# A change to a kernel

A Trainium2 kernel in raw Bass. Each change is traced through the code before it is run; then its result is given, and at the end why.

## The inputs

From the reference program:

~~~python
D_MODEL = 1024
BATCH = 1
SEQ = 512
DEPTH = 2
N_A_LAYERS = DEPTH // 2
N_B_LAYERS = DEPTH - N_A_LAYERS
CHUNK = 128
GMLP_WIDTH = 2 * D_MODEL
GMLP_GROUPS = 16
GMLP_GROUP_DIM = GMLP_WIDTH // GMLP_GROUPS
N_HEADS = 16
HEAD_DIM = D_MODEL // N_HEADS
Q_BLOCK = 128
FFN_HIDDEN = -(-8 * D_MODEL // (3 * 256)) * 256
EPS = 1e-6
DEPTH_2 = 1
D_PLE = 256
M_HEADS = 4
M_QK = 128
M_V = 256
M_WIDTH = M_HEADS * M_V
M_CHUNK = 64
CONV_W = 4
A_HEADS = 8
A_DH = 64
A_WIDTH = A_HEADS * A_DH
IDX_HEADS = 8
IDX_DH = 64
TOPK_MAX = 256
REL_BUCKETS = 32
REL_MAX_DIST = 128
D_MIX = M_WIDTH + A_WIDTH
PROJ_SIZES = [
    M_HEADS * M_QK,
    M_HEADS * M_QK,
    M_WIDTH,
    M_WIDTH,
    M_WIDTH,
    2 * M_HEADS,
    A_WIDTH,
    A_WIDTH,
    A_WIDTH,
    A_WIDTH,
    IDX_HEADS * IDX_DH,
    IDX_DH,
    IDX_HEADS,
]
PROJ_TOTAL = int(sum(PROJ_SIZES))
SPLIT_POINTS = [int(v) for v in np.cumsum(PROJ_SIZES)[:-1]]
_drawn_inputs = setup_inputs
def setup_inputs(seed=0):
    out = dict(first_inputs(seed))
    for name, value in second_inputs(seed + 1).items():
        if name != "x":
            out[name + "_2"] = value
    return out
def setup_inputs(seed=0):
    import zlib
    import numpy as np
    out = dict(_drawn_inputs(seed))
    spreads = {}
    factors = {'pre_mix_g': 2.991,
     'post_ffn_g': 2.735,
     'a_b_in': 8.0,
     'a_ln_g': 8.0,
     'a_ln_b': 48.082,
     'kv_ada_b': 7.92,
     'kv_norm_g': 3.852,
     'k_norm_g': 8.0,
     'b_q_norm_g': 6.575,
     'rel_bias_2': 3.218,
     'm_norm_2': 3.551}
    for name, (base, spread) in spreads.items():
        noise = np.random.default_rng([zlib.crc32(name.encode()), seed]).standard_normal(out[name].shape)
        drawn = base * np.exp(spread * noise) if base else spread * noise
        out[name] = __import__('jax').numpy.asarray(drawn.astype(out[name].dtype))
    for name, factor in factors.items():
        out[name] = (out[name] * factor).astype(out[name].dtype)
    return out
~~~

## The kernel

This version passes the check below. Parts that the changes do not touch are left out, as marked.

~~~python
from contextlib import ExitStack
import numpy as np
import concourse.bass as bass
from concourse import mybir
from concourse.alu_op_type import AluOpType as ALU
F32 = mybir.dt.float32
F32R = mybir.dt.float32r
ACT = mybir.ActivationFunctionType
ds = bass.ds
P = 128
T = 512
NB = T // P
D = 1024
DC = D // P
GW = 2 * D
GC = GW // P
F = 2816
FC = F // P
# ... lines 19 to 27 left out
COLS = 256
KU = 4
RING = 4
REL_BUCKETS, REL_MAX_DIST = 32, 128
# ... lines 32 to 39 stand in the diff
UROW = 640
O_MQ, O_MV, O_MO, O_MZ = 0, 1024, 2048, 3072
O_IF, O_AQ, O_AV, O_AZ, O_IXQ, O_IXK, O_IXW = 4096, 4104, 5128, 5640, 6152, 6664, 6728
def distance_buckets():
# ... lines 44 to 46 left out
    scale = np.float32(np.log(REL_MAX_DIST / exact))
    large = exact + (np.log(ratio) / scale * np.float32(REL_BUCKETS - exact)).astype(np.int32)
# ... lines 49 to 56 stand in the diff
        self.kchunks = [kchunks, second or kchunks]
# ... lines 58 to 65 stand in the diff
    Stage("ixq", 1, DC, "act"), Stage("mqk", 2, DC, "act"), Stage("mv", 2, DC, "act", True),
    Stage("aqk", 2, DC, "act"), Stage("av", 1, DC, "act", True),
    Stage("mo", 2, DC, "act"), Stage("mz", 2, DC, "act"), Stage("az", 1, DC, "act"),
    Stage("mix_out", 2, 12, "dve", True), Stage("ple", 4, DC, "dve", True, second=DPLE // P),
]
# ... lines 71 to 78 stand in the diff
        assert unit % RING == 0 and group % 2 == 0
    return {s.name: s for s in STAGES}
def build_program(nc, io):
    S = number_stages()
    ctx = ExitStack()
    with ctx:
        def sem(name):
            return ctx.enter_context(nc.semaphore(name))
        base = 16512
        cursor = [base]
        def place(name, shape, dt=F32, at=None):
            size = int(np.prod(shape[1:])) * 4
            if at is None:
                at = cursor[0]
                cursor[0] += (size + 31) // 32 * 32
            return nc.alloc_sbuf_tensor_at(name, shape, dt, offset=at)
        K = 1024
        ring_at = cursor[0]
        raw = place("raw", [P, RING, KU, COLS])
        w_lo = place("w_lo", [P, RING, KU, COLS], F32R, at=ring_at)
        w_hi = place("w_hi", [P, RING, KU, COLS], F32R)
        x_tok = place("x_tok", [P, NB, D])
        h_at = cursor[0]
        hh = place("hh", [P, DC, T], F32R)
        hl = place("hl", [P, DC, T], F32R)
        y_h = place("y_h", [P, NB, D], at=h_at)
# ... lines 105 to 107 left out
        ones = place("ones", [P, P])
        head_ones = place("head_ones", [P, P])
        par_a = place("par_a", [P, 112])
        par_b = place("par_b", [P, 112])
        par_c = place("par_c", [P, 80])
        mod = place("mod", [P, 112])
# ... lines 114 to 116 left out
        scol = place("scol", [P, 8])
        bcol = place("bcol", [P, 8])
        c_act = place("c_act", [P, 8])
# ... lines 120 to 124 left out
        stat_at = cursor[0]
        stats = place("stats", [P, NB, 8, 6])
        m_stat = place("m_stat", [P, 5, MH, NB], at=stat_at)
# ... lines 128 to 133 stand in the diff
        ada_acc = place("ada_acc", [P, 2, COLS])
        iw = place("iw", [P, NB, IH])
# ... lines 136 to 143 left out
        rowinv = place("rowinv", [P, 2, NB])
        sel = place("sel", [MH, MH, P])
# ... lines 146 to 152 stand in the diff
        v = place("v", [P, NB, GW], at=ph + 32 * K)
        ada_first = place("ada_first", [P, ADA_PE, DC, COLS], at=ph)
        ada_next = place("ada_next", [P, ADA_SETUP - ADA_PE, DC, COLS], at=ph + 32 * K)
        ada_setup = place("ada_setup", [P, ADA_PAIRS - ADA_PE, COLS], at=ph + 82 * K)
        x_first = place("x_first", [P, DC, T], at=ph + 16 * K)
        ws_raw = place("ws_raw", [P, 16, P], at=ph + 48 * K)
        y_mlp = place("y_mlp", [P, NB, D], at=ph + 32 * K)
        ws_t = place("ws_t", [P, 16, P], at=ph + 64 * K)
        b_in = place("b_in", [P, GW], at=ph + 72 * K)
# ... lines 162 to 164 left out
        act_hi = place("act_hi", [P, FC, T], F32R, at=ph)
# ... lines 166 to 220 left out
        ms = ctx.enter_context(nc.psum_tensor("ms", [P, T], F32))
        ada_ps = ctx.enter_context(nc.psum_tensor("ada_ps", [P, T], F32))
# ... lines 223 to 229 stand in the diff
        ada_next_in = [sem(f"ada_next_in{s}") for s in range(ADA_SETUP - ADA_PE)]
        ada_landed = [sem("ada_landed0"), sem("ada_landed1")]
        c_in, c_ps, ada_setup_ready, kept_ready = sem("c_in"), sem("c_ps"), sem("ada_setup_ready"), sem("kept_ready")
        xstd_ready, xinv_ready, xn_dve, xn_act = (sem(n) for n in ("xstd_ready", "xinv_ready", "xn_dve", "xn_act"))
        par_in, x_landed, ws_in, b_in_in, q_bias_in, gates_in = (sem(n) for n in (
            "par_in", "x_landed", "ws_in", "b_in_in", "q_bias_in", "gates_in"))
        wf_in, fox_nd_out, xw_in, one_hot_in, rel_u_out, p_landed = (sem(n) for n in (
            "wf_in", "fox_nd_out", "xw_in", "one_hot_in", "rel_u_out", "p_landed"))
        stored, consts, par_t, par_ok, c_ok, xt_ps = (sem(n) for n in (
            "stored", "consts", "par_t", "par_ok", "c_ok", "xt_ps"))
        x_ready, ada_used, ada_ready, ada_sum, ada_col, sq_ready = (sem(n) for n in (
            "x_ready", "ada_used", "ada_ready", "ada_sum", "ada_col", "sq_ready"))
        sum_ready, std_ready, t_ready, h_hi, h_ready = (sem(n) for n in (
            "sum_ready", "std_ready", "t_ready", "h_hi", "h_ready"))
        sg_ready, a_hi, act_ready, ws_masked, wst_ps, wst_ready = (sem(n) for n in (
            "sg_ready", "a_hi", "act_ready", "ws_masked", "wst_ps", "wst_ready"))
        v_added, v_gelu, ln_moments, ln_std, v_norm, r_ps = (sem(n) for n in (
            "v_added", "v_gelu", "ln_moments", "ln_std", "v_norm", "r_ps"))
        r_read, mix_ps, mix_read, hsq_ready, hs_ps, hstd = (sem(n) for n in (
# ... lines 249 to 269 left out
        fx.update(q=q_fox, k=k_fox, v=v_fox, pairs=NH // 2, toeplitz=False, qz_free=(f_ps, 1), mb_free=None)
        dx.update(q=aq, k=ak, v=av, pairs=AH // 2, toeplitz=True, qz_free=(mt_ps, 1), mb_free=(m_s_ready, MH + 1))
        block = ctx.enter_context(nc.Block())
        def times(eng, n, body, unroll=False):
            if n <= 1 or unroll:
                for i in range(n):
                    body(i)
            else:
                with eng.Fori(0, n) as i:
                    body(i)
        def unit_no(st, i, j, x):
            return st.unit0 + i * st.per_body + (len(st.units[0]) if j else 0) + x
# ... lines 282 to 284 left out
        def load_unit(sp, st, src, i, j, x):
            n, s, (k0, nk) = unit_no(st, i, j, x), slot_of(st, i, j, x), st.units[j][x]
            sp.wait_ge(w_used, n + 1)
            for dst, ap in src(i, j, k0, nk, raw[:, s, 0:nk, :]):
                sp.dma_start(dst, ap).then_inc(landed[s], 16)
# ... lines 290 to 294 left out
        src_of = {}
# ... lines 296 to 311 left out
        for name, c0 in (("ixq", O_IXQ), ("mqk", O_MQ), ("mv", O_MV), ("aqk", O_AQ), ("av", O_AV), ("mo", O_MO),
                         ("mz", O_MZ), ("az", O_AZ)):
# ... lines 314 to 319 left out
        for st in STAGES:
            st.dmas = 2 if st.name.startswith("gu") else 1
        total = 0
        for st in STAGES:
            st.landed0 = total
            total += 16 * st.dmas * st.per_body * st.iters // RING
        def landed_value(st, i, j, x):
            at = (len(st.units[0]) if j else 0) + x
            if isinstance(i, int):
                rounds = (i * st.per_body + at) // RING
            else:
# ... lines 331 to 344 stand in the diff
                load_unit(sp, st, src_of[name], i, j, x)
        def load_stage(sp, name, ada=None, unroll=False, skip=0):
            st = S[name]
            def group(i, j):
                load_group(sp, name, i, j)
                if ada:
                    ada(i, j)
            def body(i):
                group(i, 0)
                group(i, 1)
            if skip % 2:
                group(skip // 2, 1)
            first = (skip + 1) // 2
            if unroll or st.iters - first <= 1 or st.per_body % RING:
                for i in range(first, st.iters):
                    body(i)
            else:
                with sp.Fori(first, st.iters) as i:
                    body(i)
        CH = {"h0": 0, "y": 8, "h1": 24, "hkv": 32, "h2": 40, "og": 48, "h3": 56, "h4": 64, "mix": 72, "xg": 84, "pt": 92}
# ... lines 365 to 387 left out
        def attention_sp(sp, a, source):
            def body(i):
                for e in range(2):
                    sp.wait_ge(a["mb_ready"], 2 * i + e + 1)
                    sp.dma_start(a["rb"][:, e, :], source(2 * i + e)).then_inc(a["rb_in"][e], 16)
            times(sp, a["pairs"], body, unroll=a["toeplitz"])
        def attention_pool(pool, a):
            pool.nop().then_inc(a["mb_ready"], 2)
            def body(i):
                for e in range(2):
                    h = 2 * i + e
                    pool.wait_ge(a["rb_in"][e], 16 * (i + 1))
                    pool.wait_ge(a["lg_ready"], 4 * h + 4)
                    if isinstance(h, int) and h == 1 and a["mb_free"]:
                        pool.wait_ge(*a["mb_free"])
                    for b in range(NB):
                        lo = (NB - 1 - b) * P if a["toeplitz"] else 0
                        last = pool.tensor_tensor(a["mb"][:, e, OFF[b]:OFF[b] + WIDTH[b]], a["rb"][:, e, lo:lo + WIDTH[b]],
                                                  a["mask"][:, OFF[b]:OFF[b] + WIDTH[b]], ALU.add)
                    last.then_inc(a["mb_ready"], 1)
# ... lines 408 to 415 left out
        def attention_act(act, a):
            act.nop().then_inc(a["pt_act"], 1)
            def stage(i):
                act.wait_ge(a["s_ps"], 8 * i + 1)
                for e in range(2):
                    half = slice(64 * e, 64 * e + 64)
# ... lines 422 to 439 left out
            def step(i, e):
# ... lines 441 to 455 left out
        def attention_pe(pe, a):
# ... lines 457 to 495 left out
            def step(i, e):
# ... lines 497 to 504 left out
        def attention_dve(dve, a):
# ... lines 506 to 533 left out
            def step(i, e):
# ... lines 535 to 543 left out
        def lead(eng, name, split, epilogue, following, unroll=False):
            st = S[name]
            def body(i):
                split(eng, st, i, 1)
                epilogue(st, i, 0)
                split(eng, st, i + 1, 0)
                epilogue(st, i, 1)
            times(eng, st.iters - 1, body, unroll or st.per_body % RING != 0)
            split(eng, st, st.iters - 1, 1)
            epilogue(st, st.iters - 1, 0)
            if following:
                split(eng, S[following], 0, 0)
            epilogue(st, st.iters - 1, 1)
# ... lines 557 to 564 left out
        def split_hi(act, st, i, j, units=slice(None)):
            for x, (_, nk) in list(enumerate(st.units[j]))[units]:
# ... lines 567 to 578 stand in the diff
            return acc[:, j]
        def sums_tok(j):
            return acc[:, j].rearrange("p a (b n) -> p (a b) n", b=2)
        @block.sync
        def _(sp):
            sp.dma_start(c_row[:], io["c"][0].rearrange("(k p) -> k p", p=P)).then_inc(c_in, 16)
            def whole_step(dst, s, landed_sem):
                sp.dma_start(dst, ada_w[0][:, COLS * s:COLS * (s + 1)].rearrange("(k p) n -> p k n", p=P)).then_inc(landed_sem, 16)
# ... lines 587 to 599 left out
            sp.wait_ge(ada_ready, ADA_SETUP - ADA_PAIRS)
            sp.dma_start(ws_raw[:], io["a_w_s"][0].rearrange("g t s -> t g s")).then_inc(ws_in, 16)
            sp.dma_start(b_in[:], io["a_b_in"][0:1, GW:2 * GW].broadcast_to([P, GW])).then_inc(b_in_in, 16)
# ... lines 603 to 607 left out
            def par(dst, src, s):
                sp.dma_start(dst, src).then_inc(s, 16)
            par(kvbf[:], io["kv_b_f"].rearrange("(h a) -> h a", a=1), gates_in)
# ... lines 611 to 636 stand in the diff
            for name in ("v", "q", "gate"):
                load_stage(sp, name)
# ... lines 639 to 655 left out
            sp.dma_start(io["rel_u"], row_u[:].unsqueeze(1).broadcast_to([AH, P, UROW])).then_inc(rel_u_out, 16)
# ... lines 657 to 673 left out
        def _(act):
# ... lines 675 to 677 left out
            def par(dst, src):
# ... lines 679 to 733 left out
            def epi_u(st, i, j):
                wait_sums(act, st, i, j)
                for m in range(2):
                    col = 4 * i + 2 * j + m
# ... lines 738 to 769 left out
            def gu_epilogue(st, i, j):
                wait_sums(act, st, i, j)
                act.wait_ge(acc_read["dve"], st.read0 + 2 * i + j + 1)
                act.activation(tmp[:, j, :], sums(j)[:, 0, :], ACT.Silu).then_inc(sg_ready, 1)
# ... lines 774 to 812 left out
            def v_epilogue(st, i, j):
                if (i, j) == (1, 1):
                    log_sigmoid(gl_f[:, 1, :], 1)
                tokens_epilogue(v_fox)(st, i, j)
                if (i, j) == (0, 0):
                    head_deviation(6)
# ... lines 819 to 954 left out
        def _(pool):
# ... lines 956 to 975 left out
            def lo_chunks(name, n, hi, lo, k0=0):
                for k in range(k0, k0 + n):
                    c = CH[name] + k
                    pool.wait_ge(h_hi, c + 1)
# ... lines 980 to 997 stand in the diff
                f = 2 * i + j
# ... lines 999 to 1005 stand in the diff
            pool.memset(fx["mask"][:], 0.0)
# ... lines 1007 to 1012 left out
            pool.tensor_tensor(wf_lo[:], wf_raw[:], wf_hi[:].bitcast(F32), ALU.subtract).then_inc(sw_split, 1)
# ... lines 1014 to 1023 left out
            pool.wait_ge(w_used, S["ixq"].unit0 + RING)
# ... lines 1025 to 1053 left out
        def _(pe):
# ... lines 1055 to 1059 left out
            def gemm(name, hi, lo, ready, ready0, after=None, unroll=False, second=None, before_chunk=None):
                st = S[name]
                before = STAGES[STAGES.index(st) - 1] if st.group0 else None
                def body(i):
                    for j in range(2):
                        pe.wait_ge(acc_read[st.reader], st.read0 + 2 * i + j + 1)
                        if before and before.reader != st.reader:
                            pe.wait_ge(acc_read[before.reader], before.read0 + before.groups + j + 1)
                        a_hi, a_lo, a_ready, a_ready0 = second if second and j else (hi, lo, ready, ready0)
# ... lines 1069 to 1075 stand in the diff
                                    before_chunk(i, j, k)
                                pe.wait_ge(a_ready, a_ready0 + k + 1)
                                if st.token_major:
                                    for b in range(NB):
                                        blk = slice(b * P, (b + 1) * P)
                                        wh, wl = w_hi[:, s, kk, :], w_lo[:, s, kk, :]
                                        ins = products(sums_tok(j)[:, b, :], ((a_hi[:, k, blk], wh), (a_hi[:, k, blk], wl), (a_lo[:, k, blk], wh)),
                                                       k == 0 and b % 2 == 0, k == kc - 1, True)
                                else:
                                    for m in range(2):
                                        col = slice(m * P, (m + 1) * P)
                                        wh, wl = w_hi[:, s, kk, col], w_lo[:, s, kk, col]
                                        ins = products(sums(j)[:, m, :], ((wh, a_hi[:, k, :]), (wh, a_lo[:, k, :]), (wl, a_hi[:, k, :])),
                                                       k == 0, k == kc - 1)
                            ins.then_inc(w_used, 1)
# ... lines 1091 to 1102 stand in the diff
                return ins
            def spread_gain(n):
# ... lines 1105 to 1108 left out
            def first_to_features():
                pe.wait_ge(diag_ready, 1)
                for k in range(DC):
                    if k >= len(XT_BANKS):
                        pe.wait_ge(kept_ready, k - len(XT_BANKS) + 1)
# ... lines 1114 to 1150 left out
            for s in range(ADA_PE, ADA_PAIRS):
                pe.wait_ge(ada_setup_ready, s - ADA_PE + 1)
# ... lines 1153 to 1160 stand in the diff
                    pe.wait_ge(wst_ready, q - 1)
                for n in range(4):
                    ins = pe.transpose(aux[:, q % 2, n * P:(n + 1) * P], ws_raw[:, 4 * q + n, :], ident[:])
                ins.then_inc(wst_ps, 1)
            for q in range(4):
                pe.wait_ge(wst_ready, 3 + q % 2 if q < 2 else 4)
                if q >= 2:
# ... lines 1168 to 1174 stand in the diff
            AHEAD = 4
            def mix_tokens(g):
# ... lines 1177 to 1184 left out
            def mixing_beside(i, j, k):
                if (i, j) == (0, 0) and k + AHEAD < GC:
# ... lines 1187 to 1197 stand in the diff
                        spread_gain(n)
                    if (i, j, k) == (0, 1, 0):
                        pe.wait_ge(gain_ready, n + 1)
# ... lines 1201 to 1209 stand in the diff
                for t in (c, c + 1):
                    pe.wait_ge(hsq_ready, t + 1)
# ... lines 1212 to 1259 left out
            def indexer_beside(i, j, k):
# ... lines 1261 to 1270 left out
                for n in range(n0, n0 + per_chunk if k >= DC - IX_CHUNKS else n0):
                    b, h = 1 + n // IH, n % IH
                    half = slice(64 * (h % 2), 64 * (h % 2) + 64)
# ... lines 1274 to 1343 left out
            def x_chunks(i, j):
                g = 2 * i + j
                for k in range(max(2 * g - 2, 0), 2 * g + (2 if g == S["mix_out"].groups - 1 else 0)):
                    pe.wait_ge(acc_read["dve"], S["mix_out"].read0 + k // 2 + 3)
                    if k >= 2:
                        pe.wait_ge(t_ready, CH["xg"] + k - 1)
# ... lines 1350 to 1352 left out
            gemm("mix_out", mix_hi, mix_lo, h_ready, CH["mix"], x_chunks, unroll=True,
                 before_chunk=mix_beside)
# ... lines 1355 to 1359 left out
            gemm("ple", hh, hl, h_ready, CH["xg"], second=(pt_hi, pt_lo, h_ready, CH["pt"]))
        @block.vector
# ... lines 1362 to 1374 stand in the diff
                        ins = dve.tensor_scalar(total, w[:, kk, :], c_act[:, 0:1], None, ALU.mult)
                    else:
                        if kk:
                            dve.drain()
                        ins = dve.scalar_tensor_tensor(total, w[:, kk, :], c_act[:, k0 + kk:k0 + kk + 1], total, ALU.mult, ALU.add)
                return ins
            def ada_finish(step, par, summed):
                dve.wait_ge(ada_sum, summed)
                dve.tensor_tensor(mod[:, ds(2 * step, 2)], ada_ps[:, 2 * par:2 * par + 2], par_a[:, ds(2 * step, 2)], ALU.add) \
                    .then_inc(ada_col, 1)
# ... lines 1385 to 1388 left out
            def free_tmp(c):
                if c >= 4:
                    dve.wait_ge(h_ready, c - 3)
# ... lines 1392 to 1400 stand in the diff
                        if kept_sem is not None:
                            dve.wait_ge(kept_sem, k + 1)
                    else:
                        src = XT_BANKS[k % len(XT_BANKS)]
                        dve.wait_ge(xt_ps, XT[name] + k + 1)
                    if keep:
                        dve.tensor_copy(x_kept[:, k, :], src)
                    dve.tensor_scalar(tmp[:, c % 4, :], src, col[:, k:k + 1], shift[:, k:k + 1] if shift is not None else None,
                                      ALU.mult, ALU.add if shift is not None else ALU.bypass).then_inc(t_ready, 1)
            def gain_diagonal(gain, gate_col):
                dve.tensor_tensor(bcol[:], gate_col, gain, ALU.mult)
                dve.drain()
                dve.tensor_tensor(gain_row[:].rearrange("p (k n) -> p k n", k=DC), ident[:].unsqueeze(1).broadcast_to([P, DC, P]),
                                  bcol[:].unsqueeze(2).broadcast_to([P, DC, P]), ALU.mult).then_inc(bdiag_ready, 1)
            def gain_copy(n):
                dve.wait_ge(gain_ps, n + 1)
                dve.tensor_copy(gain_row[:].rearrange("p (a t) -> p a t", a=2), sums(1)).then_inc(gain_ready, 1)
# ... lines 1418 to 1426 left out
            def product_group(n, g, y):
                cols = slice(g * COLS, (g + 1) * COLS)
                for half in range(2):
                    blocks = slice(2 * half, 2 * half + 2)
                    if half:
                        add_square_sums(n, g)
                    else:
                        dve.wait_ge(sq_ready, 8 * n + 2 * g + 1)
# ... lines 1435 to 1444 stand in the diff
                    ins = dve.reciprocal(small[:, 4 + 2 * half:6 + 2 * half], small[:, 2 * half:2 * half + 2])
                    if half:
                        ins.then_inc(xinv_ready, 1)
                    dve.drain()
                    dve.tensor_scalar(x_scaled[:, half, :], x_tok[:, half, :], small[:, 4 + half:5 + half], None, ALU.mult).then_inc(xn_dve, 1)
            dve.wait_ge(c_ok, 1)
            for s in range(ADA_PE, ADA_SETUP):
                if s == ADA_PE + 2:
                    inverse_deviation(0)
                    dve.tensor_tensor(inv_diag[:], ident[:].unsqueeze(1).broadcast_to([P, NB, P]),
                                      small[:, 4:8].unsqueeze(2).broadcast_to([P, NB, P]), ALU.mult).then_inc(diag_ready, 1)
# ... lines 1456 to 1461 left out
                dve.drain().then_inc(ada_setup_ready if s < ADA_PAIRS else ada_ready, 1)
            dve.wait_ge(ada_first_ps, 1)
            dve.tensor_tensor(mod[:, 0:2 * ADA_PAIRS], bank(0)[:, 0:2 * ADA_PAIRS], par_a[:, 0:2 * ADA_PAIRS], ALU.add)
            for s in range(ADA_PAIRS, ADA_SETUP):
# ... lines 1466 to 1476 stand in the diff
            dve.drain()
            dve.wait_ge(q_bias_in, 16)
            for q in range(4):
                dve.wait_ge(r_ps, q + 1)
                for n in range(4):
                    g = 4 * q + n
                    ins = dve.scalar_tensor_tensor(q_bias[:, g, :], aux[:, q % 2, n * P:(n + 1) * P], par_c[:, 50 + g:51 + g],
                                                   q_bias[:, g, :], ALU.mult, ALU.add)
                ins.then_inc(r_read, 1)
# ... lines 1486 to 1505 stand in the diff
            ins.then_inc(ln_moments, 1)
# ... lines 1507 to 1511 left out
            for g in range(0, GC, V_PART):
                for b in range(NB // 2):
                    part = v[:, b, g * P:(g + V_PART) * P]
                    dve.tensor_scalar(part, part, moments[:, b, 0:1], small[:, 4 + b:5 + b], ALU.subtract, ALU.mult).then_inc(v_norm, 1)
            for g0 in range(0, GC, 2):
                for g in (g0, g0 + 1):
# ... lines 1518 to 1520 left out
                    dve.scalar_tensor_tensor(tmp[:, c % 4, :].rearrange("p (b t) -> p b t", b=NB), aux[:, g % 2, :].rearrange("p (b t) -> p b t", b=NB),
                                             par_c[:, 34 + g:35 + g], q_bias[:, g:g + 1, :].broadcast_to([P, NB, P]),
                                             ALU.mult, ALU.add).then_inc(mix_read, 1)
                dve.drain()
                for g in (g0, g0 + 1):
                    c = CH["y"] + g
                    dve.tensor_tensor(tmp[:, c % 4, :], tmp[:, c % 4, :], u[:, g, :], ALU.mult).then_inc(t_ready, 1)
# ... lines 1528 to 1560 stand in the diff
            normed("hkv", scol[:], mod[:, 48:56], keep=True)
            gain_diagonal(par_b[:, 24:32], mod[:, 80:88])
            gain_copy(2)
            def head_norm(dst, gain, c0):
                for k in range(DC):
# ... lines 1566 to 1569 left out
                    dve.scalar_tensor_tensor(dst[:, k, :], dst[:, k, :], gain, tmp[:, c % 2, :], ALU.mult, ALU.mult).then_inc(kq_ready, 1)
            dve.tensor_scalar(qgain[:], par_c[:, 33:34], DH ** -0.5, None, ALU.mult)
            head_norm(k_fox, par_c[:, 32:33], 0)
            def log_forget(f, ab, low, total, n):
                dve.scalar_tensor_tensor(ab, f, -1.0, f, ALU.mult, ALU.max).then_inc(ls_abs, 1)
# ... lines 1575 to 1584 left out
            dve.tensor_scalar(gl_f[:, 0, :], aux[0:NH, 0, :], kvbf[:], None, ALU.add).then_inc(f_read, 1)
            dve.drain()
            log_forget(gl_f[:, 0, :], gl_f[:, 1, :], gl_f[:, 2, :], gl_f[:, 3, :], 1)
            dve.tensor_scalar(gl_f[:, 4, :], gl_f[:, 3, :], -1.0, None, ALU.mult).then_inc(fox_d_ready, 1)
# ... lines 1589 to 1592 left out
            for k in range(DC):
# ... lines 1594 to 1596 left out
                dve.tensor_tensor(tmp[:, c % 4, :], aux[:, k % 2, :], gate[:, k, :], ALU.mult).then_inc(t_ready, 1)
            for g in range(4):
                product_group(2, g, y_fox)
# ... lines 1600 to 1606 stand in the diff
                product_group(3, g, y_h)
            add_normed(3, y_h)
            normed("h4", par_b[:, 72:80])
# ... lines 1610 to 1801 left out
~~~

## The check

Each version is built for the chip and then run in the instruction-level simulator with its race detector on. The run must end, and the outputs must be finite and agree with the reference within bounds. A version can fail by a data race, a semaphore race, a deadlock, NaN or inf, wrong values, a read of memory that it has not written, or a refusal by the build. The simulator fills memory that was never written with NaN and refuses most reads of bytes that still belong to an earlier tile.

## Change 1, to the kernel above

~~~diff
--- before.py
+++ after.py
@@ -32,8 +32,9 @@
 ADA_PE = 2
 ADA_SETUP = 8
 ADA_PAIRS = ADA_SETUP - 2
-ADA_STEPS = 56
-DOWN_STEP, DOWN_FROM, DOWN_EVERY = 46, 24, 6
+ADA_WIDE = 1024
+ADA_WIDES = 12
+ADA_SLOTS = 48
 IX_STEP = 6
 IX_CHUNKS = 2
 V_PART = 4
@@ -49,8 +50,8 @@
     bucket = np.where(dist < exact, dist, np.minimum(large, REL_BUCKETS - 1))
     return (bucket[None, :] == np.arange(REL_BUCKETS)[:, None]).astype(np.float32)
 class Stage:
-    def __init__(self, name, iters, kchunks, reader, token_major=False, second=None):
-        self.name, self.iters, self.reader, self.token_major = name, iters, reader, token_major
+    def __init__(self, name, iters, kchunks, reader, token_major=False, second=None, lo="pool"):
+        self.name, self.iters, self.reader, self.token_major, self.lo = name, iters, reader, token_major, lo
         def units(k):
             return [(a, min(KU, k - a)) for a in range(0, k, KU)]
         self.units = [units(kchunks), units(second or kchunks)]
@@ -58,8 +59,8 @@
         self.per_body = len(self.units[0]) + len(self.units[1])
         self.groups = 2 * iters
 STAGES = [
-    Stage("mlp_u", 4, DC, "act"), Stage("mlp_v", 4, DC, "dve", True), Stage("mlp_out", 2, GC, "dve", True),
-    Stage("gu0", 11, DC, "dve"), Stage("down0", 2, FC, "dve", True),
+    Stage("mlp_u", 4, DC, "act", lo="dve"), Stage("mlp_v", 4, DC, "dve", True, lo="dve"), Stage("mlp_out", 2, GC, "dve", True),
+    Stage("gu0", 11, DC, "dve", lo="dve"), Stage("down0", 2, FC, "dve", True),
     Stage("k", 2, DC, "act"), Stage("v", 2, DC, "act", True), Stage("q", 2, DC, "act"),
     Stage("gate", 2, DC, "act"), Stage("fox_out", 2, DC, "dve", True),
     Stage("gu1", 11, DC, "dve"), Stage("down1", 2, FC, "dve", True),
@@ -71,8 +72,10 @@
 def number_stages():
     unit = group = 0
     count = {"act": 0, "dve": 0}
+    split = {"pool": 0, "dve": 0}
     for s in STAGES:
-        s.unit0, s.group0, s.read0 = unit, group, count[s.reader]
+        s.unit0, s.group0, s.read0, s.split0 = unit, group, count[s.reader], split[s.lo]
+        split[s.lo] += s.per_body * s.iters
         unit += s.per_body * s.iters
         group += s.groups
         count[s.reader] += s.groups
@@ -128,6 +131,7 @@
         moments = place("moments", [P, NB, 2])
         sq_at = cursor[0]
         sq = place("sq", [P, 2, T])
+        ada_wide = place("ada_wide", [P, ADA_WIDE], at=cursor[0])
         inv_diag = place("inv_diag", [P, NB, P])
         gate_row = place("gate_row", [P, T])
         tmp = place("tmp", [P, 4, T])
@@ -146,7 +150,7 @@
         ph = cursor[0]
         room = 229344 - ph
         assert room >= 98 * K, room
-        ada_raw = place("ada_raw", [P, 2, KU, COLS], at=ph + 88 * K)
+        ada_raw = place("ada_raw", [P, 2, ADA_WIDE], at=ph + 88 * K)
         u = place("u", [P, GC, T], at=ph)
         y_hi = place("y_hi", [P, GC, T], F32R, at=ph)
         y_lo = place("y_lo", [P, GC, T], F32R, at=h_at)
@@ -223,7 +227,7 @@
         aux = ctx.enter_context(nc.psum_tensor("aux", [P, 2, T], F32))
         landed = [sem(f"w_landed{s}") for s in range(RING)]
         w_split_hi = sem("w_split_hi")
-        w_split = sem("w_split")
+        w_split = {"pool": sem("w_split_pool"), "dve": sem("w_split_dve")}
         w_used = sem("w_used")
         acc_read = {"act": sem("acc_read_act"), "dve": sem("acc_read_dve")}
         ada_first_in = [sem(f"ada_first_in{s}") for s in range(ADA_PE)]
@@ -331,14 +335,14 @@
                 rounds = i * (st.per_body // RING) + at // RING
             return (rounds + 1) * (16 * st.dmas) + st.landed0
         ada_w, kv_ada_w = io["ada_w"], io["kv_ada_w"]
-        def ada_round(step):
-            return step - ADA_SETUP
-        def ada_load(sp, w, c0, step):
-            n = ada_round(step)
-            for half in range(2):
-                sp.wait_ge(ada_used, 2 * n + half + 1)
-                sp.dma_start(ada_raw[:, half], w[half * 512:half * 512 + 512, ds(c0, COLS)].rearrange("(k p) n -> p k n", p=P)) \
-                    .then_inc(ada_landed[half], 16)
+        def ada_load(sp, n):
+            wide, k = 2 + n // DC, n % DC
+            w, c0 = (ada_w[0], wide) if wide < 6 else (kv_ada_w, wide - 6) if wide < 8 else (ada_w[1], wide - 8)
+            sp.wait_ge(ada_used, n + 1)
+            sp.dma_start(ada_raw[:, n % 2, :], w[k * P:(k + 1) * P, ADA_WIDE * c0:ADA_WIDE * (c0 + 1)]).then_inc(ada_landed[n % 2], 16)
+        def ada_slot_load(sp, slot):
+            ada_load(sp, 2 * slot)
+            ada_load(sp, 2 * slot + 1)
         def load_group(sp, name, i, j):
             st = S[name]
             for x in range(len(st.units[j])):
@@ -567,12 +571,12 @@
                 s = slot_of(st, i, j, x)
                 act.wait_ge(landed[s], landed_value(st, i, j, x))
                 act.activation(w_hi[:, s, 0:nk, :], raw[:, s, 0:nk, :], ACT.Copy).then_inc(w_split_hi, 1)
-        def split_lo(pool, st, i, j, units=slice(None)):
+        def split_lo(eng, st, i, j, units=slice(None)):
             for x, (_, nk) in list(enumerate(st.units[j]))[units]:
                 s = slot_of(st, i, j, x)
-                pool.wait_ge(w_split_hi, unit_no(st, i, j, x) + 1)
-                pool.tensor_tensor(w_lo[:, s, 0:nk, :], raw[:, s, 0:nk, :], w_hi[:, s, 0:nk, :].bitcast(F32),
-                                   ALU.subtract).then_inc(w_split, 1)
+                eng.wait_ge(w_split_hi, unit_no(st, i, j, x) + 1)
+                eng.tensor_tensor(w_lo[:, s, 0:nk, :], raw[:, s, 0:nk, :], w_hi[:, s, 0:nk, :].bitcast(F32),
+                                  ALU.subtract).then_inc(w_split[st.lo], 1)
         def wait_sums(eng, st, i, j):
             eng.wait_ge(w_used, done(st, i, j))
         def sums(j):
@@ -611,26 +615,22 @@
             for a in range(2):
                 par(bgate[:, a:a + 1], io["b_gate_2"][0, a * MH:(a + 1) * MH].rearrange("(h a) -> h a", a=1), gates_in)
             par(rel[:], io["rel_bias_2"], gates_in)
+            ada_slot_load(sp, 0)
+            ada_slot_load(sp, 1)
+            load_stage(sp, "mlp_u", lambda i, j: ada_slot_load(sp, 2 * i + j), skip=2, unroll=True)
+            load_stage(sp, "mlp_v", lambda i, j: ada_slot_load(sp, 8 + 2 * i + j), unroll=True)
+            load_group(sp, "mlp_out", 0, 0)
+            load_group(sp, "mlp_out", 0, 1)
+            st = S["mlp_out"]
             for j in range(2):
-                ada_load(sp, ada_w[0], COLS * (8 + j), 8 + j)
-            load_stage(sp, "mlp_u", lambda i, j: ada_load(sp, ada_w[0], COLS * (8 + 2 * i + j), 8 + 2 * i + j), skip=2)
-            load_stage(sp, "mlp_v", lambda i, j: ada_load(sp, ada_w[0], COLS * (16 + 2 * i + j), 16 + 2 * i + j))
-            load_stage(sp, "mlp_out")
-            KV0, KV1 = 24, 32
-            for i in range((KV1 - KV0) // 2):
-                for j in range(2):
-                    load_group(sp, "gu0", i, j)
-                    ada_load(sp, kv_ada_w, COLS * (2 * i + j), KV0 + 2 * i + j)
-            def layer1(i, j):
-                ada_load(sp, ada_w[1], COLS * (KV0 - KV1 + 2 * i + j), KV0 + 2 * i + j)
-            load_stage(sp, "gu0", layer1, skip=KV1 - KV0)
-            st, step = S["down0"], DOWN_STEP
-            for g in range(st.groups):
-                for x, (k0, nk) in enumerate(st.units[g % 2]):
-                    load_unit(sp, st, src_of["down0"], g // 2, g % 2, x)
-                    if step < ADA_STEPS and g * FC + k0 + nk >= DOWN_FROM + KU + DOWN_EVERY * (step - DOWN_STEP):
-                        ada_load(sp, ada_w[1], COLS * (step - KV1), step)
-                        step += 1
+                for x in range(len(st.units[j])):
+                    ada_slot_load(sp, 16 + len(st.units[0]) * j + x)
+                    load_unit(sp, st, src_of["mlp_out"], 1, j, x)
+            load_stage(sp, "gu0", lambda i, j: ada_slot_load(sp, 24 + 2 * i + j), unroll=True)
+            load_group(sp, "down0", 0, 0)
+            ada_slot_load(sp, 46)
+            ada_slot_load(sp, 47)
+            load_stage(sp, "down0", skip=1)
             load_stage(sp, "k")
             sp.wait_ge(sw_zero, 1)
             sp.dma_start(wf_raw[:, :, 0:NH], io["kv_w"][:, 2 * D:2 * D + NH].rearrange("(k p) n -> p k n", p=P)).then_inc(wf_in, 16)
@@ -980,18 +980,15 @@
                     pool.tensor_tensor(lo[:, k, :], tmp[:, c % 4, :], hi[:, k, :].bitcast(F32), ALU.subtract).then_inc(h_ready, 1)
             def nothing(st, i, j):
                 pass
-            split_lo(pool, S["mlp_u"], 0, 0)
             lo_chunks("h0", DC, hh, hl)
-            lead(pool, "mlp_u", split_lo, nothing, "mlp_v")
             pool.wait_ge(ws_in, 16)
             pool.affine_select(out=ws_raw[:], in_=ws_raw[:], compare_op=ALU.is_ge, fill=0.0, base=0,
                                pattern=[[0, 16], [-1, P]], channel_multiplier=1).then_inc(ws_masked, 1)
-            lead(pool, "mlp_v", split_lo, nothing, None)
             split_lo(pool, S["mlp_out"], 0, 0, slice(0, 1))
             for x in range(GC // KU):
                 lo_chunks("y", KU, y_hi, y_lo, KU * x)
                 split_lo(pool, S["mlp_out"], 0, 0, slice(x + 1, x + 2))
-            lead(pool, "mlp_out", split_lo, nothing, "gu0", unroll=True)
+            lead(pool, "mlp_out", split_lo, nothing, None, unroll=True)
             lo_chunks("h1", DC, hh, hl)
             pool.nop().then_inc(act_ready, 2)
             def gu_epilogue(st, i, j):
@@ -999,7 +996,10 @@
                 pool.wait_ge(a_hi, (FC if st.name == "gu1" else 0) + f + 1)
                 pool.tensor_tensor(act_lo[:, ds(f, 1), :], tmp[:, 2 + j:3 + j, :], act_hi[:, ds(f, 1), :].bitcast(F32),
                                    ALU.subtract).then_inc(act_ready, 1)
-            lead(pool, "gu0", split_lo, gu_epilogue, "down0")
+            for f in range(FC):
+                if f == FC - 1:
+                    split_lo(pool, S["down0"], 0, 0)
+                gu_epilogue(S["gu0"], f // 2, f % 2)
             lead(pool, "down0", split_lo, nothing, "k", unroll=True)
             lo_chunks("hkv", DC, hh, hl)
             pool.memset(wf_raw[:], 0.0).then_inc(sw_zero, 1)
@@ -1069,7 +1069,7 @@
                         kc = st.kchunks[j]
                         for x, (k0, nk) in enumerate(st.units[j]):
                             s = slot_of(st, i, j, x)
-                            pe.wait_ge(w_split, unit_no(st, i, j, x) + 1)
+                            pe.wait_ge(w_split[st.lo], unit_no(st, i, j, x) - st.unit0 + st.split0 + 1)
                             for kk in range(nk):
                                 k = k0 + kk
                                 if before_chunk:
@@ -1091,12 +1091,21 @@
                         if after:
                             after(i, j)
                 times(pe, st.iters, body, unroll or st.per_body % RING != 0)
-            def ada_column(step, par, setup=False):
-                n = step - ADA_PAIRS
-                pe.wait_ge(ada_ready, n + 1)
-                if not setup:
-                    pe.wait_ge(ada_col, n + 1)
+            def ada_column(step, par):
+                pe.wait_ge(ada_ready, step - ADA_PAIRS + 1)
                 column_sums(ada_ps[:, 2 * par:2 * par + 2], ada_acc[:, par, :]).then_inc(ada_sum, 1)
+            def wide_columns(q):
+                pe.wait_ge(ada_ready, ADA_SETUP - ADA_PAIRS + q + 1)
+                pe.wait_ge(ada_col, ADA_SETUP - ADA_PAIRS + q)
+                for m in range(ADA_WIDE // P):
+                    ins = pe.matmul(ada_ps[:, m:m + 1], ada_wide[:, m * P:(m + 1) * P], ones[:, 0:1], start=True, stop=True)
+                ins.then_inc(ada_sum, 1)
+            def wide_beside(slot0):
+                def before_chunk(i, j, k):
+                    slot = slot0 + 2 * i + j
+                    if k == 2 and slot % 4 == 0 and slot:
+                        wide_columns(slot // 4 - 1)
+                return before_chunk
             def column_sums(dst, src):
                 for m in range(2):
                     ins = pe.matmul(dst[:, m:m + 1], src[:, m * P:(m + 1) * P], ones[:, 0:1], start=True, stop=True)
@@ -1153,8 +1162,8 @@
                 ins = column_sums(bank(0)[:, 2 * s:2 * s + 2], ada_setup[:, s - ADA_PE, :])
             ins.then_inc(ada_first_ps, 1)
             for s in range(ADA_PAIRS, ADA_SETUP):
-                ada_column(s, s % 2, True)
-            gemm("mlp_u", hh, hl, h_ready, CH["h0"], lambda i, j: ada_column(8 + 2 * i + j, j))
+                ada_column(s, s % 2)
+            gemm("mlp_u", hh, hl, h_ready, CH["h0"], unroll=True, before_chunk=wide_beside(0))
             pe.wait_ge(ws_masked, 1)
             for q in range(4):
                 if q >= 2:
@@ -1168,7 +1177,7 @@
                     pe.wait_ge(r_read, q - 1)
                 pe.matmul(aux[:, q % 2, :], ones[:], ws_t[:, 4 * q:4 * q + 4, :].rearrange("p g t -> p (g t)"),
                           start=True, stop=True).then_inc(r_ps, 1)
-            gemm("mlp_v", hh, hl, h_ready, CH["h0"], lambda i, j: ada_column(16 + 2 * i + j, j))
+            gemm("mlp_v", hh, hl, h_ready, CH["h0"], unroll=True, before_chunk=wide_beside(8))
             pe.wait_ge(r_read, 4)
             pe.wait_ge(acc_read["dve"], S["mlp_v"].read0 + S["mlp_v"].groups + 2)
             spread_gain(0)
@@ -1187,11 +1196,13 @@
                     mix_tokens(k + AHEAD)
                 if (i, j, k) == (0, 1, 0):
                     pe.wait_ge(gain_ready, 1)
+                if (i, j, k) in ((0, 0, 8), (1, 0, 2)):
+                    wide_columns(3 + i)
             for g in range(AHEAD):
                 mix_tokens(g)
             gemm("mlp_out", y_hi, y_lo, h_ready, CH["y"], unroll=True, before_chunk=mixing_beside)
             x_to_features(0, "h1")
-            gemm("gu0", hh, hl, h_ready, CH["h1"], lambda i, j: ada_column(24 + 2 * i + j, j))
+            gemm("gu0", hh, hl, h_ready, CH["h1"], unroll=True, before_chunk=wide_beside(24))
             def gain_beside(n, k_at):
                 def before_chunk(i, j, k):
                     if (i, j, k) == (0, 0, k_at):
@@ -1201,9 +1212,8 @@
                 return before_chunk
             def last_columns(i, j, k):
                 gain_beside(1, 4 * KU)(i, j, k)
-                n, off = divmod((2 * i + j) * FC + k - DOWN_FROM, DOWN_EVERY)
-                if off == 0 and 0 <= n < ADA_STEPS - DOWN_STEP:
-                    ada_column(DOWN_STEP + n, n % 2)
+                if (i, j, k) == (0, 1, 2):
+                    wide_columns(ADA_WIDES - 1)
             gemm("down0", act_hi, act_lo, act_ready, 2, unroll=True, before_chunk=last_columns)
             x_to_features(1, "hkv")
             def head_squares(c):
@@ -1362,13 +1372,26 @@
         def _(dve):
             dve.nop().then_inc(acc_read["dve"], 2)
             dve.nop().then_inc(ada_used, 2)
-            def ada_step(step, par):
-                ada_finish(step - 2, par, step - ADA_PAIRS)
-                for half in range(2):
+            def ada_chunk(n):
+                q, k = divmod(n, DC)
+                if k == 0 and q:
+                    wide_finish(q - 1)
+                dve.wait_ge(ada_landed[n % 2], 16 * (n // 2 + 1))
+                if k == 0:
+                    dve.tensor_scalar(ada_wide[:], ada_raw[:, n % 2, :], c_act[:, 0:1], None, ALU.mult).then_inc(ada_used, 1)
+                else:
                     dve.drain()
-                    dve.wait_ge(ada_landed[half], 16 * ada_round(step) + 16)
-                    ada_chunks(ada_acc[:, par, :], ada_raw[:, half], half * KU).then_inc(ada_used, 1)
-                dve.drain().then_inc(ada_ready, 1)
+                    dve.scalar_tensor_tensor(ada_wide[:], ada_raw[:, n % 2, :], c_act[:, k:k + 1], ada_wide[:], ALU.mult, ALU.add) \
+                        .then_inc(ada_used, 1)
+                if k == DC - 1:
+                    dve.drain().then_inc(ada_ready, 1)
+            def ada_slot(slot):
+                ada_chunk(2 * slot)
+                ada_chunk(2 * slot + 1)
+            def wide_finish(q):
+                dve.wait_ge(ada_sum, ADA_SETUP - ADA_PAIRS + q + 1)
+                cols = slice(2 * ADA_SETUP + DC * q, 2 * ADA_SETUP + DC * (q + 1))
+                dve.tensor_tensor(mod[:, cols], ada_ps[:, 0:DC], par_a[:, cols], ALU.add).then_inc(ada_col, 1)
             def ada_chunks(total, w, k0):
                 for kk in range(w.shape[1]):
                     if k0 + kk == 0:
@@ -1392,9 +1415,11 @@
             def modulation(gain, scale):
                 dve.scalar_tensor_tensor(scol[:], scale, 1.0, gain, ALU.add, ALU.mult)
                 dve.drain()
-            def normed(name, col, shift=None, keep=False, kept=None, kept_sem=None):
+            def normed(name, col, shift=None, keep=False, kept=None, kept_sem=None, between=None):
                 for k in range(DC):
                     c = CH[name] + k
+                    if k == 4 and between is not None:
+                        between()
                     free_tmp(c)
                     if kept is not None:
                         src = kept[:, k, :]
@@ -1435,10 +1460,12 @@
                     ins = dve.tensor_tensor(y[:, blocks, cols], sums_tok(g % 2)[:, blocks, :],
                                             gain_row[:, cols].unsqueeze(1).broadcast_to([P, 2, COLS]), ALU.mult)
                 ins.then_inc(acc_read["dve"], 1)
-            def add_normed(n, y):
+            def add_normed(n, y, between=None):
                 inverse_deviation(n + 1)
                 for b in range(NB):
                     dve.scalar_tensor_tensor(x_tok[:, b, :], y[:, b, :], small[:, 4 + b:5 + b], x_tok[:, b, :], ALU.mult, ALU.add).then_inc(x_ready, 1)
+                if between is not None:
+                    between()
                 for half in range(2):
                     dve.drain()
                     dve.wait_ge(xstd_ready, 2 * n + half + 1)
@@ -1466,11 +1493,11 @@
                 ada_finish(s, s % 2, ADA_SETUP - ADA_PAIRS)
             dve.drain()
             modulation(par_b[:, 0:8], mod[:, 8:16])
-            normed("h0", scol[:], mod[:, 0:8], kept=x_first, kept_sem=kept_ready)
-            def u_body(i):
-                for j in range(2):
-                    ada_step(8 + 2 * i + j, j)
-            times(dve, S["mlp_u"].iters, u_body)
+            normed("h0", scol[:], mod[:, 0:8], kept=x_first, kept_sem=kept_ready,
+                   between=lambda: split_lo(dve, S["mlp_u"], 0, 0))
+            def u_epilogue(st, i, j):
+                ada_slot(2 * i + j)
+            lead(dve, "mlp_u", split_lo, u_epilogue, "mlp_v", unroll=True)
             for q in range(4):
                 dve.wait_ge(wst_ps, q + 1)
                 dve.tensor_copy(ws_t[:, 4 * q:4 * q + 4, :].rearrange("p g t -> p (g t)"), aux[:, q % 2, :]).then_inc(wst_ready, 1)
@@ -1486,20 +1513,17 @@
             dve.drain()
             gain_diagonal(par_b[:, 16:24], mod[:, 16:24])
             dve.wait_ge(b_in_in, 16)
-            st = S["mlp_v"]
-            def v_body(i):
-                for j in range(2):
-                    ada_step(16 + 2 * i + j, j)
-                    wait_sums(dve, st, i, j)
-                    c = COLS * (2 * i + j)
-                    dve.tensor_tensor(v[:, :, ds(c, COLS)], sums_tok(j), b_in[:, ds(c, COLS)].unsqueeze(1).broadcast_to([P, NB, COLS]),
-                                      ALU.add).then_inc(acc_read["dve"], 1)
-                    dve.drain().then_inc(v_added, 1)
-                    dve.wait_ge(v_gelu, 2 * i + j + 1)
-                    for b in range(NB):
-                        dve.bn_stats(stats[:, b, ds(2 * i + j, 1), :].rearrange("p a s -> p (a s)"),
-                                     v[:, b, ds(c, COLS)])
-            times(dve, st.iters, v_body)
+            def v_epilogue(st, i, j):
+                ada_slot(8 + 2 * i + j)
+                wait_sums(dve, st, i, j)
+                c = COLS * (2 * i + j)
+                dve.tensor_tensor(v[:, :, c:c + COLS], sums_tok(j), b_in[:, c:c + COLS].unsqueeze(1).broadcast_to([P, NB, COLS]),
+                                  ALU.add).then_inc(acc_read["dve"], 1)
+                dve.drain().then_inc(v_added, 1)
+                dve.wait_ge(v_gelu, 2 * i + j + 1)
+                for b in range(NB):
+                    dve.bn_stats(stats[:, b, 2 * i + j, :], v[:, b, c:c + COLS])
+            lead(dve, "mlp_v", split_lo, v_epilogue, None, unroll=True)
             dve.drain()
             for b in range(NB):
                 ins = dve.bn_aggr(moments[:, b, :], stats[:, b, :, :].rearrange("p a s -> p (a s)"))
@@ -1528,33 +1552,32 @@
             gain_copy(0)
             for g in range(4):
                 product_group(0, g, y_mlp)
+                if g < 2:
+                    for slot in range(16 + 4 * g, 20 + 4 * g):
+                        ada_slot(slot)
             modulation(par_b[:, 32:40], mod[:, 32:40])
-            add_normed(0, y_mlp)
+            add_normed(0, y_mlp, between=lambda: split_lo(dve, S["gu0"], 0, 0))
             normed("h1", scol[:], mod[:, 24:32])
-            def feed_forward(name, l, ada=None):
-                st = S[name]
-                def body(i):
-                    for j in range(2):
-                        if ada is not None:
-                            ada_step(ada + 2 * i + j, j)
-                        wait_sums(dve, st, i, j)
-                        f = 2 * i + j
-                        dve.wait_ge(sg_ready, l * FC + f + 1)
-                        dve.wait_ge(act_ready, l * FC + f + 1)
-                        dve.tensor_tensor(tmp[:, 2 + j, :], sums(j)[:, 1, :], tmp[:, j, :], ALU.mult).then_inc(acc_read["dve"], 1)
-                        dve.drain()
-                        dve.tensor_copy(act_hi[:, ds(f, 1), :], tmp[:, 2 + j:3 + j, :]).then_inc(a_hi, 1)
-                times(dve, st.iters, body)
-            feed_forward("gu0", 0, 24)
+            def gated(st, l, i, j):
+                wait_sums(dve, st, i, j)
+                f = 2 * i + j
+                dve.wait_ge(sg_ready, l * FC + f + 1)
+                dve.wait_ge(act_ready, l * FC + f + 1)
+                dve.tensor_tensor(tmp[:, 2 + j, :], sums(j)[:, 1, :], tmp[:, j, :], ALU.mult).then_inc(acc_read["dve"], 1)
+                dve.drain()
+                dve.tensor_copy(act_hi[:, ds(f, 1), :], tmp[:, 2 + j:3 + j, :]).then_inc(a_hi, 1)
+            def gu0_epilogue(st, i, j):
+                ada_slot(24 + 2 * i + j)
+                gated(st, 0, i, j)
+            lead(dve, "gu0", split_lo, gu0_epilogue, None, unroll=True)
+            ada_slot(46)
+            ada_slot(47)
             gain_diagonal(par_b[:, 48:56], mod[:, 40:48])
             gain_copy(1)
-            for s in range(DOWN_STEP, ADA_STEPS):
-                ada_step(s, s % 2)
-                if s in (49, 53, 55):
-                    product_group(1, (49, 53, 55).index(s), y_h)
-            product_group(1, 3, y_h)
-            for s in (54, 55):
-                ada_finish(s, s % 2, ADA_STEPS - ADA_PAIRS)
+            for g in range(4):
+                product_group(1, g, y_h)
+                if g == 1:
+                    wide_finish(ADA_WIDES - 1)
             dve.drain()
             modulation(par_b[:, 64:72], mod[:, 56:64])
             add_normed(1, y_h)
@@ -1600,7 +1623,10 @@
             modulation(par_b[:, 40:48], mod[:, 96:104])
             add_normed(2, y_fox)
             normed("h3", scol[:], mod[:, 88:96])
-            feed_forward("gu1", 1)
+            def gu1_body(i):
+                for j in range(2):
+                    gated(S["gu1"], 1, i, j)
+            times(dve, S["gu1"].iters, gu1_body)
             gain_diagonal(par_b[:, 56:64], mod[:, 104:112])
             gain_copy(3)
             for g in range(4):
~~~

### Trace

1. The diff, in order.
- Constants: 12 wide columns of 1024 replace the 256-wide steps. `Stage` gains `lo`; mlp_u, mlp_v and gu0 get `lo="dve"`; `split0` counts per splitter.
- SBUF: `ada_wide` placed at the cursor of `inv_diag`; `ada_raw` becomes [P,2,1024].
- Semaphore `w_split` becomes a pair. `ada_load` moves one 128x1024 chunk.
- SP: slots 0..47 spread over mlp_u, mlp_v, mlp_out, gu0, down0.
- Pool: loses the splits of three stages; keeps mlp_out and down0.
- PE: new wait index; `wide_columns` writes ada_ps columns 0..7 from inside the gemms.
- DVE: `ada_chunk`, `wide_finish`, `between` hooks, three `lead` loops, `gated`.

2. Space. `ada_wide` is 4096 B at the offset of `inv_diag` (4·128·4 = 2048 B), followed by `gate_row` (512·4 = 2048 B). It ends exactly where `tmp` starts. `ada_raw` stays 2·1024·4 = 8192 B, equal to 2·4·256·4. No growth.

3. Can the first write of `ada_wide` hit a live `inv_diag`? PE's `first_to_features` waits `diag_ready`, and its products are kept by another engine under `kept_ready`. DVE runs `normed("h0", ...)`, whose k=7 pass has `dve.wait_ge(kept_ready, 8)`, before chunk 0. All eight feature products are therefore done. Later norms go through `x_scaled`. The users of `gate_row` are left out; no printed line touches it between h0 and down0.

4. Weight indices. n=0 gives wide 2, `ada_w[0]` columns 2048.., where step 8 used to start. n=32 gives wide 6, kv columns 0..; n=48 gives wide 8, `ada_w[1]` columns 0; n=95 gives wide 13, columns 5120..6143. `wide_finish(q)` writes mod 16+8q..24+8q, so q=4 gives 48:56 (kv) and q=11 gives 104:112. Row k·P+p meets `c_act[:, k]`, as in the old `(k p)` layout.

5. Buffers of `ada_raw`. The load waits `ada_used >= n+1`; with the initial 2 this means chunk n-2 has been used. DVE waits `16 * (n // 2 + 1)` on the semaphore of that slot. Only one DMA per semaphore is in flight, which meets the Trainium skill's DMA warning that two DMAs sharing one semaphore can satisfy a wait early. Each accumulation after k=0 has `dve.drain()` before it, so the same-engine read-after-write is covered.

6. Handshake of the sums. Setup leaves ada_ready, ada_sum and ada_col at 2. `wide_columns(q)` waits ada_ready 3+q (after chunk 8q+7) and ada_col 2+q (finish of q-1). `wide_finish(q)` waits ada_sum 3+q. Chunk 8(q+1) calls `wide_finish(q)` before overwriting `ada_wide`, so PE's reads are complete. The same pair orders PE and DVE on the ada_ps bank. Every column is a single start=True, stop=True product, so clearing bits there costs nothing.

7. Is every q issued once on PE? mlp_u slot 4: q0. mlp_v slots 8, 12: q1, q2. mlp_out (0,0,8) and (1,0,2): q3, q4. gu0 slots 24, 28, ..., 44: q5..q10. down0 (0,1,2): q11. On DVE, finishes 0..10 come at slots 4, 8, ..., 44, and 11 after product group 1 of down0. Complete.

8. Split counts. DVE order: mlp_u split0 0, mlp_v 16, gu0 32. Pool: mlp_out 0, down0 16. PE's `unit_no - st.unit0 + st.split0 + 1` matches the order in which each engine splits. Each semaphore has one incrementing engine.

9. Can the DVE split at k=4 of h0 starve? It waits for ACT's hi split of units 0 and 1, with t_ready already at 4. ACT's order is left out. In the passing version Pool split those units before its first lo chunk, and DVE's k=4 waited for h_ready 1; so ACT's split could not depend on more than t_ready 4. The new wait needs no more than that.

10. mlp_u, middle trip. DVE: split group 5, slot 4. Slot 4 starts with `wide_finish(0)`, waiting for PE at group 4, k=2. Group 4 was split before slot 3, and slot 3 supplies ada_ready 3. The load of group 5 follows slot 4's load on SP, which needs only slot 3 consumed, and waits for group 3's units. No cycle. At the end, mlp_v (0,0) is split before slot 7; PE's q1 then needs slot 7, already past. PE's transposes need `ws_masked`, now issued by Pool right after the h0 lo chunks and `ws_in`.

11. mlp_v. The split of group g+1 precedes epilogue g; epilogue g waits v_gelu g+1, and ACT's hi split of g+1 is fed by a load needing only slot 8+g-1 used and group g-1 consumed. PE's q2 in group 12 needs slot 11. Clear.

12. mlp_out. SP loads both groups of i=0, then slot 16, unit (1,0,0), slot 17, and so on. Slot 17 needs slot 16 consumed, which follows product group 0. Does that product need a later load? It needs PE group 0 and its squares; groups (0,0) and (0,1) were loaded before. Slots 17..19 need PE to consume units 0..2 of (0,1), free to run after `gain_copy(0)`. Slot 16 finishes q3, issued at (0,0,8). Product group 1 may sit behind the hi split of all of (1,0) on ACT; unit (1,0,3) follows slot 19's load, which needs slot 18, consumed already. Slot 20 finishes q4 at PE (1,0,2), which needs slot 19 and acc_read 11 from product group 0. No cycle.

13. gu0 entry. `between` in `add_normed` runs after the four x_ready increments. The load of gu0 (0,0) comes after slot 23's load, needing slot 22; slots 20..23 are behind DVE. ACT's place for this hi split is left out; the old Pool lead needed it before the h1 lo chunks.

14. gu0 and down0. Slot 44 waits PE group 20 at k=2, which needs slot 43, earlier. SP then loads all six units of down0 (0,0); units 4 and 5 wait for PE to consume units 0 and 1 (k<8, act_ready up to 10). PE enters after acc_read for f=20, which `gated` gives before slot 45. Slots 46 and 47 follow, and the gain diagonal after them; PE stops for it only at k=16. q11 at (0,1,2) needs slot 47, before `gain_copy(1)`. Pool splits down0 (0,0) before f=21, after f=20, where the old lead had it. `skip=1` loads (0,1) and then iteration 1: nothing lost or doubled.

15. Uses of mod: 16:24 is finished at slot 4, 24:32 at slot 8, 32:40 at slot 12, 40:48 at slot 16, 48:64 by slot 24, 104:112 before the drain after down0. Each precedes its reader.

16. Operands. The DVE lo split reads two SBUF tensors starting at partition 0, writes F32R over the same raw bytes element for element, and waits for w_split_hi. The next DMA into the slot waits for w_used from PE, which waited for w_split. Legal and ordered.

17. Weighing. No certain fault was met. The riskiest new access is `ada_wide` over `inv_diag`/`gate_row`, closed by the kept_ready wait at k=7 and `wide_finish` at each k=0. The remaining doubt is unprinted ACT order and `gate_row`. The forecast is a pass.

Verdict before the run: it passes the check (chance of passing: 87 in 100).

### Result

The version passed the check. It also gave the right result on a Trainium2 chip.

## Why change 1 passed

A near version failed with a data race:

~~~text
PsumBankConflict: PSUM bank conflict (core 0): DVE READ(ada_ps) and the earlier PE WRITE(ada_ps) both use PSUM bank 5, partitions 0-31, and nothing orders them: the earlier instruction is PE instruction #2186 and engine DVE is only synchronized with PE instructions through #2166.
Prior Instruction I-6522 :  PE Matmult out=[dt.float32@ada_ps_set+7:[[512, 128], [1, 1]]] in=[dt.float32@ones_59_set:[[128, 128], [1, 1]], dt.float32@ada_wide_79_set+896:[[1024, 128], [1, 128]]] start_tensor_calc=True stop_tensor_calc=True tile_size=(128, 128) tile_position=(0, 0)  update:S[ada_sum]++1
[cut]
~~~

From that version to this one:

~~~diff
--- before.py
+++ after.py
@@ -1197,6 +1197,6 @@
                 if (i, j, k) == (0, 1, 0):
                     pe.wait_ge(gain_ready, 1)
-                if (i, j, k) in ((0, 0, 8), (1, 0, 2), (1, 1, 2)):
-                    wide_columns(3 + 2 * i // 2 + i * j)
+                if (i, j, k) in ((0, 0, 8), (1, 0, 2)):
+                    wide_columns(3 + i)
             for g in range(AHEAD):
                 mix_tokens(g)
~~~

The handshake holds because each `wide_columns(q)` is issued exactly once and adds one to `ada_sum`. `wide_finish(q)` waits for `ADA_SETUP - ADA_PAIRS + q + 1`, that is 3+q, which is the count just after call q. The calls are q0 in mlp_u, q1 and q2 in mlp_v, q3 and q4 from `if (i, j, k) in ((0, 0, 8), (1, 0, 2)):`, q5 to q10 from `wide_beside(24)`, and q11 in down0: twelve for `ADA_WIDES = 12`.

The near version adds (1, 1, 2), where `3 + 2 * i // 2 + i * j` gives 5. gu0 at slot 24 then issues q5 again. The first q5 already brings `ada_sum` to 8, so `wide_finish(5)` can pass its wait before the second q5, and every later finish waits one call short. The message shows this: a PE write of the eighth column, from `ada_wide` with `ada_sum` incremented, is newer than what DVE has waited for. The pair is likely `wide_finish(5)` against the repeated q5, since the message does not name q.

The rule is counting in the code. The Trainium skill adds that two engines must not touch one PSUM bank and quadrant together. The near version on a chip: not run.

The trace in hindsight. Step 7 decided it, listing every q once on PE, with step 6 giving the waits 3+q that make the count matter. The recount agrees: 1+2+2+6+1 = 12 calls, finishes 0 to 10 at slots 4 to 44. Steps 3, 9 and 13 rested on left-out lines: the users of `inv_diag` and `gate_row`, and ACT's split order. The simulator pass settles those doubts for the simulator, and the chip run gave the right result. Step 17 named the aliasing of `ada_wide` as riskiest, whereas the near version shows the `ada_sum` count to be at least as easily broken.

To carry over. When a change spreads calls of a counted producer over several loops, list every call with its index and check that each occurs exactly once, because one duplicate makes every later cumulative wait pass one call early.
